# A change to a kernel

A Trainium2 kernel in Tile for eight cores. Each change is traced through the code before it is run; then its result is given, and at the end why.

## The inputs

From the reference program:

~~~python
D_MODEL = 1024
BATCH = 1
SEQ = 512
DEPTH = 2
CTX_LEN = 256
GRID_W = 64
SSD_D_INNER = 2 * D_MODEL
SSD_HEADDIM = 64
SSD_HEADS = SSD_D_INNER // SSD_HEADDIM
SSD_GROUPS = 8
SSD_HPG = SSD_HEADS // SSD_GROUPS
SSD_STATE = 128
SSD_CONV = 5
SSD_CHUNK = 128
SSD_GN = SSD_GROUPS * SSD_STATE
XBC_WIDTH = SSD_D_INNER + 2 * SSD_GN
POOL_WIDTH = D_MODEL
POOL_WINDOWS = (2, 4, 8, 16)
POOL_GROUP = POOL_WIDTH // len(POOL_WINDOWS)
FFN_HIDDEN = -(-(8 * D_MODEL) // (3 * 256)) * 256
IN_COLS = SSD_D_INNER + XBC_WIDTH + 2 * SSD_HEADS + POOL_WIDTH + 2 * D_MODEL
IN_SPLITS = (SSD_D_INNER,
             SSD_D_INNER + XBC_WIDTH,
             SSD_D_INNER + XBC_WIDTH + 2 * SSD_HEADS,
             SSD_D_INNER + XBC_WIDTH + 2 * SSD_HEADS + POOL_WIDTH)
EPS = 1e-6
kernel_name = "hybrid_ssd_pool_dit_block"
_drawn_inputs = setup_float32
def setup_float32(seed: int = 0) -> dict:
    key = jax.random.key(0)
    ks = jax.random.split(key, 24)
    f32 = jnp.float32
    def nrm(k, shape, scale):
        return jax.random.normal(k, shape, f32) * scale
    H = SSD_HEADS
    dt0 = jnp.exp(jax.random.uniform(ks[10], (DEPTH, 2, H), f32, minval=math.log(1e-3), maxval=math.log(1e-1)))
    return {
        "x": nrm(ks[0], (BATCH, SEQ, D_MODEL), 1.0),
        "c": nrm(ks[1], (BATCH, D_MODEL), 1.0),
        "ctx": nrm(ks[2], (BATCH, CTX_LEN, D_MODEL), 1.0),
        "c_ctx": nrm(ks[3], (D_MODEL,), 1.0),
        "w_ada": nrm(ks[4], (DEPTH, D_MODEL, 6 * D_MODEL), 0.5 * D_MODEL ** -0.5),
        "b_ada": nrm(ks[5], (DEPTH, 6 * D_MODEL), 0.02),
        "g_mix": 1.0 + nrm(ks[6], (DEPTH, D_MODEL), 0.05),
        "w_in": nrm(ks[7], (DEPTH, D_MODEL, IN_COLS), D_MODEL ** -0.5),
        "conv_w": nrm(ks[8], (DEPTH, SSD_CONV, XBC_WIDTH), SSD_CONV ** -0.5),
        "conv_b": nrm(ks[9], (DEPTH, XBC_WIDTH), 0.02),
        "dt_bias": dt0 + jnp.log(-jnp.expm1(-dt0)),
        "a_log": jnp.log(jax.random.uniform(ks[11], (DEPTH, 2, H), f32, minval=1.0, maxval=16.0)),
        "d_skip": 1.0 + nrm(ks[12], (DEPTH, 2, H), 0.05),
        "ssd_norm_w": 1.0 + nrm(ks[13], (DEPTH, SSD_D_INNER), 0.05),
        "w_ssd_out": nrm(ks[14], (DEPTH, SSD_D_INNER, D_MODEL), SSD_D_INNER ** -0.5),
        "pool_w": nrm(ks[15], (DEPTH, len(POOL_WINDOWS), POOL_GROUP, POOL_GROUP), POOL_GROUP ** -0.5),
        "pool_scale": 1.0 + nrm(ks[16], (DEPTH, POOL_WIDTH), 0.1),
        "w_pool_out": nrm(ks[17], (DEPTH, POOL_WIDTH, D_MODEL), POOL_WIDTH ** -0.5),
        "w_out": nrm(ks[18], (DEPTH, D_MODEL, D_MODEL), D_MODEL ** -0.5),
        "g_ffn": 1.0 + nrm(ks[19], (DEPTH, D_MODEL), 0.05),
        "w_gate_up": nrm(ks[20], (DEPTH, D_MODEL, 2 * FFN_HIDDEN), D_MODEL ** -0.5),
        "w_down": nrm(ks[21], (DEPTH, FFN_HIDDEN, D_MODEL), FFN_HIDDEN ** -0.5),
        "g_final": 1.0 + nrm(ks[22], (D_MODEL,), 0.05),
    }
def setup_float32(seed=0):
    import zlib
    import numpy as np
    out = dict(_drawn_inputs(seed))
    spreads = {}
    factors = {'ctx': 8.0,
     'c_ctx': 6.357,
     'g_mix': 2.716,
     'conv_b': 8.0,
     'd_skip': 8.0,
     'ssd_norm_w': 4.934,
     'pool_scale': 2.696,
     'g_ffn': 2.734}
    for name, (base, spread) in spreads.items():
        noise = np.random.default_rng([zlib.crc32(name.encode()), seed]).standard_normal(out[name].shape)
        drawn = base * np.exp(spread * noise) if base else spread * noise
        out[name] = __import__('jax').numpy.asarray(drawn.astype(out[name].dtype))
    for name, factor in factors.items():
        out[name] = (out[name] * factor).astype(out[name].dtype)
    return out
def setup_inputs():
    return {k: jnp.asarray(v).astype(jnp.bfloat16) for k, v in setup_float32(0).items()}
~~~

## The kernel

This version passes the check below. Parts that the changes do not touch are left out, as marked.

~~~python
from contextlib import ExitStack
import ml_dtypes
import numpy as np
import concourse.bass as bass
from concourse import mybir
BF = mybir.dt.bfloat16
F32 = mybir.dt.float32
I32 = mybir.dt.int32
A = mybir.AluOpType
F = mybir.ActivationFunctionType
GROUPS = [list(range(8))]
EPS = 1e-6
RSQRT_MAGIC = 1597463007.0
DEPTH = 2
def input_shard_spec():
    m = ("core_a", "core_b", "hbm")
    return {"ctx": (None, m, None), "w_down": (None, m, None)}
def pool_matrix(length, window):
    t = np.arange(length)
    lo = np.clip(t - window // 2, 0, length)
    hi = np.clip(t + window // 2, 0, length)
    s = np.arange(length)[:, None]
    m = ((s >= lo[None]) & (s < hi[None])) / (hi - lo)[None].astype(np.float64)
    return m - np.eye(length)
# ... lines 25 to 30 left out
    ident = np.eye(128, dtype=np.float32)
    ones = np.ones((128, 128), np.float32)
# ... lines 33 to 44 left out
class Unit:
    T = 32
    L = 256
    def __init__(self, name, stream, half):
        self.n = name
        self.half = half
        self.s = stream
class Stream:
    def __init__(self, name, names):
        self.n = name
        self.units = [Unit(u, self, h) for h, u in enumerate(names)]
        self.nu = len(names)
        self.L = 256 * self.nu
        self.T = 32 * self.nu
        self.nch = 2 * self.nu
def kernel(tc, ins, outs):
    nc = tc.nc
    v, sc, pe, gp = nc.vector, nc.scalar, nc.tensor, nc.gpsimd
# ... lines 63 to 65 left out
    X, C = Stream("x", "pq"), Stream("c", "c")
    UC, (UP, UQ) = C.units[0], X.units
    UNITS = (UC, UP, UQ)
    with ExitStack() as es:
        pool = es.enter_context(tc.sbuf_pool(name="sb", bufs=1))
        wk = es.enter_context(tc.sbuf_pool(name="wk", bufs=2))
# ... lines 72 to 74 left out
        def mm():
            return psA.tile([128, 512], F32, name="mm")
        def tp():
            return psT.tile([128, 1024], BF, name="tp")
        def sm():
            return psS.tile([128, 512], F32, name="sm")
        def T_(shape, dt, name, p=pool, **k):
            return p.tile(shape, dt, name=name, **k)
        def exchange(dst, src, sb=None, **kw):
            with tc.collective(replica_groups=GROUPS, shared_outs=[dst], sems=1) as cc:
                inc = cc.remote_dma_broadcast_einops(dst, src, remote_sem=cc.sems[0], **kw)
                cc.wait_inc(cc.sems[0], inc, acquire=[dst])
        def gather(dst, src):
            exchange(dst, src, repeat="R p f -> S p R f")
        def alltoall(dst, src):
            exchange(dst, src, rearrange="R p S f -> S p R f")
        pid = nc.sync.partition_id()
# ... lines 92 to 95 left out
        def wld(out, in_, after=None, depth=DEPTH):
            i = ld(out=out, in_=in_)
            if depth == 0:
                tc.add_manual_dep(i.ins, after.ins.name, sync_dep, reason="load behind")
                return i
            if len(chain) >= depth:
                tc.add_manual_dep(i.ins, chain[-depth].ins.name, sync_dep, reason="bounded weight loads in flight")
            if after is not None:
                tc.add_manual_dep(i.ins, after.ins.name, sync_dep, reason="load behind")
            chain.append(i)
            return i
# ... lines 107 to 127 left out
        def load_ada(l, part):
            src = ins["w_ada"][l].rearrange("(k p) c -> p k c", p=128)
            if part == 0:
                wld(wada_t[:, l, :, 0:256], src[:, :, bass.ds(pid * 256, 256)])
            else:
                for h in range(2):
                    wld(wada_t[:, l, 4 * h:4 * h + 4, 256:768], src[:, 4 * h:4 * h + 4, bass.ds(pid * 512 + 2048, 512)])
        load_ada(0, 0)
        ld(out=xrow[0:32], in_=ins["x"][0][bass.ds(pid * 32, 32)])
        ld(out=xrow[32:64], in_=ins["x"][0][bass.ds(pid * 32 + 256, 32)])
        warm = T_([1, 2], F32, "warm")
        v.memset(warm[:], 0.0)
        sc.activation(warm[:, 1:2], warm[:, 0:1], F.Silu)
        ident, ones = ident_t[:], cons[:, 0]
        M2 = cons[:, 1:3]
        S2 = cons[:, 3:5]
        def load_vectors(after_pool, after_act):
            cw = ins["conv_w"][:, :, :].rearrange("l t c -> (l t) c")
            cb_ = ins["conv_b"][:, :]
            rows = [
                (0, 20, cw[:, bass.ds(gpid * 256, 256)].rearrange("a (b p) -> a b p", p=128)),
                (20, 40, cw[:, 2048:4096].rearrange("a (q w) -> a q w", q=2)[:, :, bass.ds(gpid * 128, 128)]),
# ... lines 150 to 156 left out
            for lo, hi, src in rows:
                i = gl_(out=pack2[lo:hi], in_=src)
                tc.add_manual_dep(i.ins, after_pool.ins.name, sync_dep, reason="behind the first exchange")
            i = gl_(out=pmt[:], in_=pm_d[bass.ds(gpid, 1)].rearrange("o p a b -> p (o a) b"))
            tc.add_manual_dep(i.ins, after_pool.ins.name, sync_dep, reason="behind the first exchange")
            i = al(out=cons[:], in_=cons_d[:, 128:768].rearrange("p (a b) -> p a b", b=128))
            tc.add_manual_dep(i.ins, after_act.ins.name, order_dep, reason="behind the conditioning")
        wi, wgu, wdn, wso, wpo, wou, plw = [], [], [], [], [], [], []
        def load_win(l, after=None):
            w = T_([128, 8, 1160], BF, "wi", tag="wi")
            src = ins["w_in"][l].rearrange("(k p) c -> p k c", p=128)
            def cols(o, base, n, step, parts, **kw):
                k = 8 // parts
                for h in range(parts):
                    wld(w[:, k * h:k * h + k, o:o + n], src[:, k * h:k * h + k, bass.ds(pid * step + base, n)], **kw)
            parts = 1 if l == 0 else 2
            def pd():
                kw = {} if l else {"after": after, "depth": 0}
                for d in range(2):
                    cols(896 + 4 * d, 6144 + 32 * d, 4, 4, 1, **kw)
                cols(768, 6208, 128, 128, parts)
# ... lines 178 to 191 left out
        def load_pool(l, after=None):
            a = T_([128, 4, 2, 256], BF, "plw", tag="plw")
            wld(a[:], ins["pool_w"][l].rearrange("g (b p) o -> p g b o", p=128), after)
            plw.append(a)
            a = T_([128, 8, 1024], BF, "wpo", tag="wpo")
            for h in range(4):
                wld(a[:, 2 * h:2 * h + 2], after=after if h == 0 else None, in_=ins["w_pool_out"][l].rearrange("(k p) c -> p k c", p=128)[:, 2 * h:2 * h + 2])
            wpo.append(a)
        def load_wso(l):
            a = T_([128, 16, 1024], BF, "wso", tag="wso")
            for h in range(8):
                wld(a[:, 2 * h:2 * h + 2], ins["w_ssd_out"][l].rearrange("(k p) c -> p k c", p=128)[:, 2 * h:2 * h + 2])
            wso.append(a)
        def load_wou(l):
            a = T_([128, 8, 1024], BF, "wou", tag="wi")
            for h in range(4):
                wld(a[:, 2 * h:2 * h + 2], ins["w_out"][l].rearrange("(k p) c -> p k c", p=128)[:, 2 * h:2 * h + 2])
            wou.append(a)
        def load_ffn(l):
            a = T_([128, 8, 704], BF, "wgu", tag="wpo")
            src = ins["w_gate_up"][l].rearrange("(k p) c -> p k c", p=128)
            for h in range(2):
                wld(a[:, 4 * h:4 * h + 4, 0:352], src[:, 4 * h:4 * h + 4, bass.ds(pid * 352, 352)])
                wld(a[:, 4 * h:4 * h + 4, 352:704], src[:, 4 * h:4 * h + 4, bass.ds(pid * 352 + 2816, 352)])
            wgu.append(a)
            a = T_([128, 3, 1024], BF, "wdn", tag="wdn")
            wld(a[:, 0:2], ins["w_down"][l][0:256].rearrange("(k p) c -> p k c", p=128))
            wld(a[0:96, 2], ins["w_down"][l][256:352])
            wdn.append(a)
        def rsqrt(ms, shape, scale, name):
            p, f = shape
            val = T_([p, f], F32, name + "_v", wk, tag="rsv%d_%d" % (p, f))
            v.tensor_scalar(out=val[:], in0=ms, scalar1=scale, scalar2=EPS, op0=A.mult, op1=A.add)
            y = T_([p, f], I32, name + "_y", wk, tag="rsy%d_%d" % (p, f))
            v.tensor_scalar(out=y[:], in0=val[:].bitcast(I32), scalar1=-0.5, scalar2=RSQRT_MAGIC, op0=A.mult, op1=A.add)
            cur = y[:].bitcast(F32)
            for n in range(2):
                t = T_([p, f], F32, name + "_t%d" % n, wk, tag="rst%d_%d" % (p, f))
                v.tensor_tensor(out=t[:], in0=cur, in1=cur, op=A.mult)
                v.scalar_tensor_tensor(out=t[:], in0=t[:], scalar=-0.5, in1=val[:], op0=A.mult, op1=A.mult)
                z = T_([p, f], F32, name + "_z%d" % n, wk, tag="rsz%d%d_%d" % (n, p, f))
                v.scalar_tensor_tensor(out=z[:], in0=t[:], scalar=1.5, in1=cur, op0=A.add, op1=A.mult)
                cur = z[:]
            return cur
        hx, mine, xT = {}, {}, {}
        def own_rows(row, n, units, engine):
            sqj = T_([n, 1024], BF, "sqj", wk, tag="gl", bufs=4)
            ssq0 = T_([n, 1], F32, "ssq0_%d" % n)
            if engine is v:
                v.scalar_tensor_tensor(out=sqj[:], in0=row[:], scalar=1.0, in1=row[:], op0=A.mult, op1=A.mult, accum_out=ssq0[:])
            else:
                sc.activation(sqj[:], row[:], F.Square, accum_out=ssq0[:])
            r0 = rsqrt(ssq0[:], (n, 1), 1.0 / 1024, "r0_%d" % n)
            xnr = T_([n, 1024], BF, "xnr_%d" % n, tag="mp_x" if n == 64 else "xdt_c")
            v.tensor_scalar(out=xnr[:], in0=row[:], scalar1=r0, scalar2=None, op0=A.mult)
            t3 = tp()
            for k in range(8):
                pe.transpose(t3[:, n * k:n * k + n], xnr[:, 128 * k:128 * k + 128], ident[0:n, 0:n])
            for u in units:
                m = T_([128, 8, 32], BF, "mine_" + u.n, wk, tag="b_" + u.n)
                v.tensor_copy(m[:], t3[:, 0:8 * n].rearrange("p (k t) -> p k t", k=8)[:, :, 32 * u.half:32 * u.half + 32])
                mine[u.n] = m
        own_rows(crow, 32, C.units, v)
        t1 = tp()
        pe.transpose(t1[:, 0:16], packc[:], ident[0:16, 0:16])
        cs = T_([128, 8, 2], BF, "cs")
        cond = sc.activation(cs[:].rearrange("p k c -> p c k"), t1[:, 0:16].rearrange("p (c k) -> p c k", c=2), F.Silu)
# ... lines 259 to 261 left out
        v.tensor_copy(v1[:], t1[:, 0:12])
        def adaln(l, lo, hi, out):
            ps = sm()
            for j in range(lo, hi):
                for k in range(8):
                    pe.matmul(ps[:, 2 * j:2 * j + 2], lhsT=wada_t[:, l, k, 128 * j:128 * j + 128], rhs=cs[:, k, :], start=k == 0, stop=k == 7)
            row = 2 * l if lo == 0 else 4 + 4 * l
            v.tensor_tensor(out=out, in0=ps[:, 2 * lo:2 * hi].rearrange("p (j c) -> p j c", c=2),
                            in1=v1[:, row:row + hi - lo].unsqueeze(2).to_broadcast([128, hi - lo, 2]), op=A.add)
# ... lines 271 to 278 left out
        with tc.collective(replica_groups=GROUPS, shared_outs=[m0all[:]] + [flat[u.n] for u in UNITS], sems=4) as cc:
            jobs = [(m0all[:], m0[:].rearrange("p j c -> p (j c)"))] + [(flat[u.n], mine[u.n][:].rearrange("p k t -> p (k t)")) for u in UNITS]
            incs = [cc.remote_dma_broadcast_einops(d, q, remote_sem=sem, repeat="R p f -> S p R f") for (d, q), sem in zip(jobs, cc.sems)]
            for (d, q), sem, inc in zip(jobs, cc.sems, incs):
                cc.wait_inc(sem, inc, acquire=[d])
        first = v.tensor_copy(mv[0][:, 0:16], m0all[:].rearrange("p r (j c) -> p (r j) c", c=2))
        t4 = tp()
# ... lines 286 to 289 left out
        for s, row in ((C, crow), (X, xrow)):
# ... lines 291 to 294 left out
            tc.add_manual_dep(i.ins, first.ins.name, sync_dep, reason="behind the first exchange")
# ... lines 296 to 303 left out
        gn = [{}, {}]
# ... lines 305 to 334 left out
        for u in UNITS:
            h = hx[u.n]
            a, b = gn[0]["a1", u.s.n], gn[0]["sh1", u.s.n]
            for k in range(8):
                if k % 3 != 2:
                    last_vmod = v.tensor_scalar(out=h[:, :, k, :], in0=h[:, :, k, :], scalar1=a[:, k:k + 1], scalar2=b[:, k:k + 1], op0=A.mult, op1=A.add)
                else:
                    last_mod = sc.activation(h[:, :, k, :], h[:, :, k, :], F.Identity, scale=a[:, k:k + 1], bias=b[:, k:k + 1])
        negA = T_([128, 2, 8], F32, "negA")
        ne = sc.activation(negA[:], hv[:, 1].rearrange("p l d r -> p l (d r)"), F.Exp)
        tc.add_manual_dep(ne.ins, last_mod.ins.name, order_dep, reason="one table switch")
        v.tensor_scalar(out=negA[:], in0=negA[:], scalar1=-1.0, scalar2=None, op0=A.mult)
        dsk = T_([128, 2, 4], F32, "dsk")
        i = v.tensor_tensor(out=dsk[:], in0=hv[:, 2, :, 0], in1=hv[:, 2, :, 1], op=A.add)
        tc.add_manual_dep(i.ins, last_vmod.ins.name, order_dep, reason="behind the modulation")
        def square(n, w=32):
            sq = T_([128, 8, w], BF, "sq_" + n, wk, tag="b_" + n)
            sc.activation(sq[:], xT[n], F.Square)
            return sq
        def norm_mod(n, sq, gain, shift, name):
            w = 64 if n == "x" else 32
            xg = T_([128, 8, w], F32, "xg_" + n, wk, tag="f_" + n, bufs=1 if n == "x" else 2)
            v.tensor_tensor(out=xg[:], in0=xT[n], in1=gain.unsqueeze(2).to_broadcast([128, 8, w]), op=A.mult)
            ps = sm()
            for k in range(8):
                pe.matmul(ps[:, 0:w], lhsT=ones, rhs=sq[:, k, :], start=k == 0, stop=k == 7)
            r = rsqrt(ps[:, 0:w], (128, w), 1.0 / 1024, name).unsqueeze(1).to_broadcast([128, 8, w])
            m = T_([128, 8, w], BF, "mine_" + n, wk, tag="b_" + n)
            v.tensor_tensor(out=xg[:], in0=xg[:], in1=r, op=A.mult)
            if n == "x":
                mh = m[:].rearrange("p k t -> p (k t)").rearrange("p (h k t) -> p h k t", h=2, k=8)
                for h in range(2):
                    v.tensor_tensor(out=mh[:, h], in0=xg[:, :, 32 * h:32 * h + 32], in1=shift.unsqueeze(2).to_broadcast([128, 8, 32]), op=A.add)
                return [mh[:, 0], mh[:, 1]]
            v.tensor_tensor(out=m[:], in0=xg[:], in1=shift.unsqueeze(2).to_broadcast([128, 8, 32]), op=A.add)
            return m[:]
        def conv_diag(l):
            dg = T_([128, 4, 5, 128], BF, "dg", tag="dg")
            for b in range(4):
                for t in range(5):
                    c = (20 * (b // 2)) + 2 * (5 * l + t) + b % 2
                    gp.tensor_scalar(out=dg[:, b, t], in0=ident, scalar1=vec[:, c:c + 1], scalar2=0.0, op0=A.mult, op1=A.add)
            ds = T_([128, 4, 128], BF, "dskd", tag="dskd")
            for r in range(4):
                gp.tensor_scalar(out=ds[:, r], in0=ident, scalar1=dsk[:, l, r:r + 1], scalar2=0.0, op0=A.mult, op1=A.add)
            return dg, ds
        def new_conv(s):
            up = T_([128, 4, s.L + 4], BF, "up_" + s.n, tag="up_" + s.n)
            xb = T_([128, 4, s.L], BF, "xb_" + s.n, tag="xb_" + s.n)
            gp.memset(up[:, :, 0:2], 0.0)
            gp.memset(up[:, :, s.L + 2:s.L + 4], 0.0)
            return up, xb
        def proj_conv(l, u, up, blocks):
            ps = mm()
            o = 2 + 256 * u.half
            for i, b in enumerate(blocks):
                for k in range(8):
                    pe.matmul(ps[:, 256 * i:256 * i + 256], lhsT=wi[l][:, k, 128 * b:128 * b + 128], rhs=hx[u.n][:, :, k, :], start=k == 0, stop=k == 7)
            n = len(blocks)
            (v.tensor_copy if blocks[0] else sc.copy)(up[:, blocks[0]:blocks[0] + n, o:o + 256], ps[:, 0:256 * n].rearrange("p (b t) -> p b t", b=n))
        def conv_taps(l, s, up, xb, dg, b):
            ps = mm()
            for t in range(5):
                pe.matmul(ps[:, 0:s.L], lhsT=dg[:, b, t], rhs=up[:, b, t:t + s.L], start=t == 0, stop=t == 4)
            sc.activation(xb[:, b], ps[:, 0:s.L], F.Silu, bias=vec[:, 40 + 4 * (b // 2) + 2 * l + b % 2:41 + 4 * (b // 2) + 2 * l + b % 2])
        def proj_gates(l, s):
            s2 = T_([128, 8, 3, s.nu, 32], BF, "s2_" + s.n, tag="s2_" + s.n)
            for q in range(2):
                ps = mm()
                for u in s.units:
                    for k in range(8):
                        pe.matmul(ps[:, 256 * u.half:256 * u.half + 256], lhsT=wi[l][:, k, 904 + 128 * q:1032 + 128 * q],
                                  rhs=hx[u.n][:, :, k, :], start=k == 0, stop=k == 7)
                sc.activation(s2[:, :, 1 + q].rearrange("p r h t -> p h r t"), ps[:, 0:s.L].rearrange("p (h r t) -> p h r t", h=s.nu, r=8), F.Tanh, scale=0.5)
            return s2
        def new_pd(s, want_pool):
            raw = T_([128, 2, s.nch, 4], F32, "dtr_" + s.n, wk)
            pu = T_([128, s.nch, 128], BF, "pu_" + s.n, tag="pu_" + s.n) if want_pool else None
            return raw, pu
        def tokens_mm(ps, l, s, c, lo, n):
            u = s.units[c // 2]
            for k in range(8):
                for q in range(4):
                    pe.matmul(ps[32 * q:32 * q + 32, 0:n], lhsT=hx[u.n][:, 4 * (c % 2) + q, k, :], rhs=wi[l][:, k, lo:lo + n],
                              start=k == 0, stop=k == 7, skip_group_check=True)
        def proj_pd(l, s, raw, pu, c):
            lo = 768 if pu is not None else 896
            n = 904 - lo
            ps = mm()
            tokens_mm(ps, l, s, c, lo, n)
            done = v.tensor_tensor(out=raw[:, :, c], in0=ps[:, n - 8:n].rearrange("p (d r) -> p d r", d=2), in1=hv[:, 0, l], op=A.add)
            if pu is not None:
                v.tensor_copy(pu[:, c], ps[:, 0:128])
            return done
        def new_z(s):
            return T_([128, s.nch, 256], BF, "zs_" + s.n, tag="zs_" + s.n)
        def proj_z(l, s, zs, c):
            ps = mm()
            tokens_mm(ps, l, s, c, 512, 256)
            sc.activation(zs[:, c], ps[:, 0:256], F.Silu)
# ... lines 435 to 483 left out
        def new_tok(s, full):
            tok = T_([128, s.nch, 384], BF, "tok_" + s.n, tag="tok_" + s.n)
            xd = T_([128, s.nch, 2, 256], BF, "xd_" + s.n, tag="xd_" + s.n)
            xdt = T_([128, s.nch, 2, 256], BF, "xdt_" + s.n, tag="xdt_" + s.n) if full else None
            return tok, xd, xdt
        def tokens(s, c, xb, tok, xd, xdt, dt, e2, eng=None):
            t = tp()
            for b in range(3):
# ... lines 492 to 525 left out
        def weights(s, c, xb, e):
            cs_ = slice(128 * c, 128 * c + 128)
            cb = sm()
            pe.matmul(cb[:, 0:128], lhsT=xb[:, 2, cs_], rhs=xb[:, 3, cs_], start=True, stop=True)
            cbm = T_([128, 2, 128], BF, "cbm", wk)
            v.tensor_tensor(out=cbm[:], in0=cb[:, 0:128].unsqueeze(1).to_broadcast([128, 2, 128]), in1=M2, op=A.mult)
            wt = T_([128, 2, 4, 128], BF, "wt", wk, tag="gl", bufs=4)
            v.tensor_tensor(out=wt[:], in0=e[:, c].unsqueeze(1).to_broadcast([128, 2, 4, 128]),
                            in1=cbm[:].unsqueeze(2).to_broadcast([128, 2, 4, 128]), op=A.mult)
            return wt
        def intra(u, wts, tok, xdt, ds):
            y = mm()
            for j in range(2):
                c = 2 * u.half + j
                for r in range(4):
                    o = y[:, 256 * j + 64 * r:256 * j + 64 * r + 64]
                    pe.matmul(o, lhsT=ds[:, r], rhs=tok[:, c, 64 * r:64 * r + 64], start=j == 0 and r == 0, stop=False, skip_group_check=True)
                    for d in range(2):
                        pe.matmul(o, lhsT=wts[c][:, d, r], rhs=xdt[:, c, d, 64 * r:64 * r + 64], start=False, stop=False, skip_group_check=True)
            return y
        def inter(u, xb, e1, sin, after=None):
            out = []
            for j in range(2):
                c = 2 * u.half + j
                yi = mm()
                pe.matmul(yi[:], lhsT=xb[:, 3, 128 * c:128 * c + 128], rhs=sin[:, c], start=True, stop=True)
                ti = T_([128, 2, 4, 64], BF, "ti", wk, bufs=3)
                t_ = v.tensor_tensor(out=ti[:], in0=yi[:].rearrange("p (d r q) -> p d r q", d=2, r=4),
                                in1=e1[:, :, c, :].unsqueeze(3).to_broadcast([128, 2, 4, 64]), op=A.mult)
                if after is not None:
                    tc.add_manual_dep(t_.ins, after.ins.name, order_dep, reason="first half first")
                out.append(ti)
            return out
        def gated(u, y, tis, zs):
            ssq = T_([128, 2], F32, "ssq_" + u.n, wk)
            yz = T_([128, 2, 256], BF, "yz_" + u.n, tag="yz_" + u.n)
            for j in range(2):
                for d in range(2):
                    pe.matmul(y[:, 256 * j:256 * j + 256], lhsT=ident, rhs=tis[j][:, d], start=False, stop=j == 1 and d == 1, skip_group_check=True)
            v.tensor_tensor(out=yz[:].rearrange("p c f -> p (c f)"), in0=y[:], in1=zs[:, 2 * u.half:2 * u.half + 2].rearrange("p c f -> p (c f)"), op=A.mult)
            jk = T_([128, 2, 256], BF, "jk", wk, bufs=1)
            sc.activation(jk[:, 0], yz[:, 0], F.Square, accum_out=ssq[:, 0:1])
            v.scalar_tensor_tensor(out=jk[:, 1], in0=yz[:, 1], scalar=1.0, in1=yz[:, 1], op0=A.mult, op1=A.mult, accum_out=ssq[:, 1:2])
            r = rsqrt(ssq[:], (128, 2), 1.0 / 256, "gr" + u.n)
            yn = T_([128, 2, 256], BF, "yn", wk)
            for j in range(2):
                last = v.tensor_scalar(out=yn[:, j], in0=yz[:, j], scalar1=r[:, j:j + 1], scalar2=None, op0=A.mult)
            return yn, last
        def send_y(l, u, yn, d3):
            t = tp()
            for b in range(2):
                for j in range(2):
                    pe.transpose(t[:, 256 * b + 128 * j:256 * b + 128 * j + 128], yn[:, j, 128 * b:128 * b + 128], ident)
            s3 = T_([128, 8, 2, 32], BF, "s3_" + u.n, tag="s3_" + u.n)
            for b in range(2):
                src = t[:, 256 * b:256 * b + 256].rearrange("p (r t) -> p r t", r=8)
                w = vec[:, 48 + 2 * l + b:49 + 2 * l + b]
                if b == 0:
                    v.tensor_scalar(out=s3[:, :, b], in0=src, scalar1=w, scalar2=None, op0=A.mult)
                else:
                    sc.activation(s3[:, :, b], src, F.Copy, scale=w)
            alltoall(d3[:, u.half], s3[:].rearrange("p r q t -> p r (q t)"))
        def new_d3(s):
            return T_([128, s.nu, 8, 64], BF, "d3_" + s.n, tag="d3_" + s.n)
        def pool_mix(l, s, d2):
            dd = d2[:].rearrange("p r (q t) -> p r q t", q=3)
            ps = mm()
            for g_ in range(4):
                for o in range(2):
                    i = 2 * g_ + o
                    for b in range(2):
                        pe.matmul(ps[:, s.T * i:s.T * i + s.T], lhsT=plw[l][:, g_, b, 128 * o:128 * o + 128], rhs=dd[:, 2 * g_ + b, 0, :], start=b == 0, stop=b == 1)
            p2 = T_([128, 8, s.T], BF, "p2_" + s.n, wk, bufs=1)
            v.tensor_tensor(out=p2[:], in0=ps[:, 0:8 * s.T].rearrange("p (k t) -> p k t", k=8),
                            in1=vec[:, 76 + 8 * l:84 + 8 * l].unsqueeze(2).to_broadcast([128, 8, s.T]), op=A.mult)
            return p2
        def pool_out(l, s, d2, p2):
            dd = d2[:].rearrange("p r (q t) -> p r q t", q=3)
            ps = mm()
            for nb in range(8):
                for k in range(8):
                    pe.matmul(ps[:, s.T * nb:s.T * nb + s.T], lhsT=wpo[l][:, k, 128 * nb:128 * nb + 128], rhs=p2[:, k], start=k == 0, stop=k == 7)
            mp = T_([128, 8, s.T], F32, "mp_" + s.n, tag="mp_" + s.n)
            v.scalar_tensor_tensor(out=mp[:], in0=dd[:, :, 2], scalar=1.0, in1=ps[:, 0:8 * s.T].rearrange("p (k t) -> p k t", k=8), op0=A.add, op1=A.mult)
            return mp
        def mix_a(l, n, lo, w, d2, d3, mp):
            dd = d2[:].rearrange("p r (q t) -> p r q t", q=3)[:, :, :, lo:lo + w]
            h0 = lo // 32
            ps = mm()
            for nb in range(8):
                for k in range(16):
                    pe.matmul(ps[:, w * nb:w * nb + w], lhsT=wso[l][:, k, 128 * nb:128 * nb + 128],
                              rhs=d3[:, h0:h0 + w // 32, k // 2, 32 * (k % 2):32 * (k % 2) + 32], start=k == 0, stop=k == 15)
            ms = T_([128, 8, w], F32, "ms_" + n, wk, tag="f_" + n, bufs=1 if n == "x" else 2)
            v.scalar_tensor_tensor(out=ms[:], in0=dd[:, :, 1], scalar=1.0, in1=ps[:, 0:8 * w].rearrange("p (k t) -> p k t", k=8), op0=A.add, op1=A.mult)
            mx = T_([128, 8, w], BF, "mx_" + n, wk, tag="b_" + n)
            v.tensor_tensor(out=mx[:], in0=ms[:], in1=mp[:, :, lo:lo + w], op=A.add)
            return mx
        def mix_b(l, n, s, mx):
            w = 64 if n == "x" else 32
            ps = mm()
            for nb in range(8):
                for k in range(8):
                    pe.matmul(ps[:, w * nb:w * nb + w], lhsT=wou[l][:, k, 128 * nb:128 * nb + 128], rhs=mx[:, k], start=k == 0, stop=k == 7)
            resid(l, n, s, "ga1", ps)
            return square(n, w)
        def mix_c(l, n, s, sq):
            return norm_mod(n, sq, gn[l]["a2", s.n][:], gn[l]["sh2", s.n], "n2" + n)
        def share(u, m):
            h = T_([128, 8, 8, 32], BF, "hx_" + u.n, tag="hx_" + u.n)
            gather(h[:].rearrange("p r k t -> p r (k t)"), m.rearrange("p k t -> p (k t)"))
            return h
        def resid(l, n, s, which, ps):
            w = 64 if n == "x" else 32
            tm = T_([128, 8, w], F32, "tm_" + n, wk, tag="f_" + n, bufs=1 if n == "x" else 2)
            v.tensor_tensor(out=tm[:], in0=ps[:, 0:8 * w].rearrange("p (k t) -> p k t", k=8),
                            in1=gn[l][which, s.n].unsqueeze(2).to_broadcast([128, 8, w]), op=A.mult)
            v.tensor_tensor(out=xT[n], in0=xT[n], in1=tm[:], op=A.add)
        ACT_TAG = {"c": "xb_c", "p": "tok_x", "q": "zs_x"}
        S4_TAG = {"c": "dg", "p": "xd_x", "q": "xdt_x"}
        def new_act(u):
            return T_([128, 3, 256], BF, "act_" + u.n, tag=ACT_TAG[u.n])
        def ffn_up(l, h2, act, blocks):
            for fb in blocks:
                w = 128 if fb < 2 else 96
                ps = mm()
                for i, o in ((0, 0), (256, 352)):
                    for k in range(8):
                        pe.matmul(ps[0:w, i:i + 256], lhsT=wgu[l][:, k, o + 128 * fb:o + 128 * fb + w], rhs=h2[:, :, k, :], start=k == 0, stop=k == 7)
                sg = T_([128, 256], BF, "sg", wk)
                sc.activation(sg[0:w], ps[0:w, 0:256], F.Silu)
                v.tensor_tensor(out=act[0:w, fb], in0=sg[0:w], in1=ps[0:w, 256:512], op=A.mult)
        def new_s4(u):
            return T_([128, 8, 8, 32], BF, "s4_" + u.n, tag=S4_TAG[u.n])
        def ffn_down(l, act, s4, blocks):
            for nb in blocks:
                ps = mm()
                for j in range(2):
                    for fb in range(3):
                        w = 128 if fb < 2 else 96
                        pe.matmul(ps[:, 256 * j:256 * j + 256], lhsT=wdn[l][0:w, fb, 128 * (nb + j):128 * (nb + j) + 128], rhs=act[0:w, fb], start=fb == 0, stop=fb == 2)
                (v.tensor_copy if nb % 4 else sc.copy)(s4[:, :, nb:nb + 2].rearrange("p r j t -> p j r t"), ps[:].rearrange("p (j r t) -> p j r t", j=2, r=8))
        def ffn_send(u, s4):
            d4 = T_([128, 8, 256], BF, "d4_" + u.n, tag="hx_" + u.n)
            alltoall(d4[:], s4[:].rearrange("p r k t -> p r (k t)"))
            return d4
        def ffn_sum(l, u, d4, more=True):
            ps = mm()
            for r in range(8):
                pe.matmul(ps[:, 0:256], lhsT=ident, rhs=d4[:, r], start=r == 0, stop=r == 7)
            resid(l, u.n, u.s, "ga2", ps)
            return square(u.n) if more else None
        def next_norm(u, sq):
            return norm_mod(u.n, sq, gn[1]["a1", u.s.n][:], gn[1]["sh1", u.s.n], "n1" + u.n)
        def next_share(u, m):
            hx[u.n] = share(u, m)
        def final_norm(n, lo, w):
            x = res["x"][:, :, lo // 32, lo % 32:lo % 32 + w]
            sq = T_([128, 8, 4, w], BF, "sqf_" + n, tag="edec_x")
            sc.activation(sq[:], x.unsqueeze(2).to_broadcast([128, 8, 4, w]), F.Square)
            m = T_([128, 2, 4, w], BF, "mf_" + n, wk, tag="b_x")
            v.tensor_tensor(out=m[:].rearrange("p j q t -> p q j t"), in0=x.rearrange("p (q j) t -> p q j t", j=2),
                            in1=vec[:, 68:76].rearrange("p (q j) -> p q j", j=2).unsqueeze(3).to_broadcast([128, 4, 2, w]), op=A.mult)
            ps = sm()
            for k in range(8):
                pe.matmul(ps[0:4 * w, 0:1], lhsT=sq[:, k].rearrange("p q t -> p (q t)"), rhs=ones[:, 0:1], start=k == 0, stop=k == 7)
            t = tp()
            for j in range(2):
                pe.transpose(t[0:4 * w, 128 * j:128 * j + 128], m[:, j].rearrange("p q t -> p (q t)"), ident)
            r = rsqrt(ps[0:4 * w, 0:1], (4 * w, 1), 1.0 / 1024, "nf" + n)
            fo = T_([4 * w, 256], BF, "fo" + n, tag="s3_" + ("p" if n == "p" else "q"))
            v.tensor_scalar(out=fo[:], in0=t[0:4 * w, 0:256], scalar1=r, scalar2=None, op0=A.mult)
            return fo
        def final_share(n, lo, w, fo):
            fa = T_([4 * w, 8, 256], BF, "fa" + n, tag="hx_" + ("p" if n == "p" else "q"))
            gather(fa[:], fo[:])
            rows = outs[0][0].rearrange("(h r t) (q w) -> h q t r w", h=2, r=8, q=4)[lo // 32, :, lo % 32:lo % 32 + w]
            for q in range(4):
                (nc.scalar if q % 2 else nc.sync).dma_start(out=rows[q], in_=fa[w * q:w * q + w])
        def half_down(l, act, s4, t0):
            av = act[:].rearrange("p f (r t) -> p f r t", r=8)[:, :, :, t0:t0 + 16]
            for nb in range(0, 8, 4):
                ps = mm()
                for j in range(4):
                    for fb in range(3):
                        w = 128 if fb < 2 else 96
                        pe.matmul(ps[:, 128 * j:128 * j + 128], lhsT=wdn[l][0:w, fb, 128 * (nb + j):128 * (nb + j) + 128], rhs=av[0:w, fb], start=fb == 0, stop=fb == 2)
                src = ps[:].rearrange("p (j r t) -> p j r t", j=4, r=8)
                for j, eng in ((0, sc.copy), (2, v.tensor_copy)):
                    eng(s4[:, :, nb + j:nb + j + 2].rearrange("p r j t -> p j r t"), src[:, j:j + 2])
        def half_send(n, s4):
            d4 = T_([128, 8, 128], BF, "d4" + n, tag="edec_c" if n == "q0" else "dg")
            alltoall(d4[:], s4.rearrange("p r k t -> p r (k t)"))
            return d4
        def half_sum(l, lo, d4):
            ps = mm()
            for r in range(8):
                pe.matmul(ps[:, 0:128], lhsT=ident, rhs=d4[:, r], start=r == 0, stop=r == 7)
            x = res["x"][:, :, lo // 32, lo % 32:lo % 32 + 16]
            tm = T_([128, 8, 16], F32, "tm16", wk, tag="f_p")
            v.tensor_tensor(out=tm[:], in0=ps[:, 0:128].rearrange("p (k t) -> p k t", k=8),
                            in1=gn[l]["ga2", "x"].unsqueeze(2).to_broadcast([128, 8, 16]), op=A.mult)
            v.tensor_tensor(out=x, in0=x, in1=tm[:], op=A.add)
        def last_ffn(l, h2):
            act = new_act(UP)
            ffn_up(l, h2["p"], act, (0, 1, 2))
            s4 = new_s4(UP)
            ffn_down(l, act, s4, (0, 2, 4, 6))
            d4 = ffn_send(UP, s4)
            act = new_act(UQ)
            ffn_up(l, h2["q"], act, (0, 1, 2))
            s4 = new_s4(UQ)[:].rearrange("p r k t -> p (r k t)").rearrange("p (h r k t) -> p h r k t", h=2, r=8, k=8)
            s4 = [s4[:, h] for h in range(2)]
            ffn_sum(l, UP, d4, False)
            half_down(l, act, s4[0], 0)
            d0 = half_send("q0", s4[0])
            fp = final_norm("p", 0, 32)
            half_down(l, act, s4[1], 16)
            d1 = half_send("q1", s4[1])
            half_sum(l, 32, d0)
            final_share("p", 0, 32, fp)
            f0 = final_norm("q0", 32, 16)
            half_sum(l, 48, d1)
            final_share("q0", 32, 16, f0)
            f1 = final_norm("q1", 48, 16)
            final_share("q1", 48, 16, f1)
        PEQ = {mybir.EngineType.PE}
        def mixer0():
            l = 0
            raw, pu, up, xb, dec, e, zs, tk, d2, d3, sin, y, s2, mp = ({} for _ in range(14))
            state = [None, None]
            for s in (C, X):
                raw[s.n], pu[s.n] = new_pd(s, True)
                up[s.n], xb[s.n] = new_conv(s)
                zs[s.n] = new_z(s)
                tk[s.n] = new_tok(s, True)
            for b in ((0, 1), (2, 3)):
                proj_conv(l, UC, up["c"], b)
            proj_conv(l, UP, up["x"], (0, 1))
            for c in range(2):
                proj_pd(l, C, raw["c"], pu["c"], c)
            for c in range(4):
                proj_pd(l, X, raw["x"], pu["x"], c)
            t4 = tp()
            pe.transpose(t4[:, 0:92], pack2[:], ident[0:92, 0:92])
            v.tensor_copy(vec[:], t4[:, 0:92])
            dg, ds = conv_diag(l)
# ... lines 773 to 801 left out
            for c in (0, 3, 1, 2):
                tokens(X, c, xb["x"], *tk["x"], dec["x"][0], dec["x"][3], v if c < 2 else gp)
            yn, _ = gated(UC, y["c"], tis, zs["c"])
            for c in range(2, 4):
                proj_z(l, X, zs["x"], c)
            sin["x"] = states(X, tk["x"][0], tk["x"][1], dec["x"][4], state, True)
            d3["c"] = new_d3(C)
# ... lines 809 to 813 left out
            mp["c"] = pool_out(l, C, d2["c"], p2)
            return xb, wt, tk, ds, dec, sin, zs, d2, d3, mp
        def finish_mixer(l, xb, wt, tk, ds, dec, sin, zs, d2, d3, mp):
            h2 = {}
            xbx, e1, tok, xdt = xb["x"], dec["x"][2], tk["x"][0], tk["x"][2]
            d3["x"] = new_d3(X)
            yp = intra(UP, wt["x"], tok, xdt, ds)
            tp_ = inter(UP, xbx, e1, sin["x"])
            yq = intra(UQ, wt["x"], tok, xdt, ds)
            np_, last = gated(UP, yp, tp_, zs["x"])
            tq = inter(UQ, xbx, e1, sin["x"], last)
            if l == 0:
                mxc = mix_a(l, "c", 0, 32, d2["c"], d3["c"], mp["c"])
                send_y(l, UP, np_, d3["x"])
                nq, _ = gated(UQ, yq, tq, zs["x"])
                sqc = mix_b(l, "c", C, mxc)
                p2 = pool_mix(l, X, d2["x"])
                send_y(l, UQ, nq, d3["x"])
                h2["c"] = share(UC, mix_c(l, "c", C, sqc))
                mp["x"] = pool_out(l, X, d2["x"], p2)
                load_ffn(l)
                mxx = mix_a(l, "x", 0, 64, d2["x"], d3["x"], mp["x"])
                act = new_act(UC)
                ffn_up(l, h2["c"], act, (0,))
                sqx = mix_b(l, "x", X, mxx)
                ffn_up(l, h2["c"], act, (1,))
                ms = mix_c(l, "x", X, sqx)
                for u in X.units:
                    h2[u.n] = share(u, ms[u.half])
                ffn_up(l, h2["c"], act, (2,))
                s4 = new_s4(UC)
                ffn_down(l, act, s4, (0, 2, 4, 6))
                return h2, (UC, ffn_send(UC, s4))
            p2 = pool_mix(l, X, d2["x"])
            nq, _ = gated(UQ, yq, tq, zs["x"])
            send_y(l, UP, np_, d3["x"])
            mp["x"] = pool_out(l, X, d2["x"], p2)
            load_ffn(l)
            send_y(l, UQ, nq, d3["x"])
            mxp = mix_a(l, "p", 0, 32, d2["x"], d3["x"], mp["x"])
            sqp = mix_b(l, "p", X, mxp)
            mxq = mix_a(l, "q", 32, 32, d2["x"], d3["x"], mp["x"])
            mp_ = mix_c(l, "p", X, sqp)
            h2["p"] = share(UP, mp_)
            sqq = mix_b(l, "q", X, mxq)
            h2["q"] = share(UQ, mix_c(l, "q", X, sqq))
            return h2
        def mixer1_ctx():
            l = 1
            dg, ds = conv_diag(l)
            raw, up, xb, tk = ({} for _ in range(4))
            raw["c"], _ = new_pd(C, False)
            up["c"], xb["c"] = new_conv(C)
            tk["c"] = new_tok(C, False)
            for c in range(2):
                proj_pd(l, C, raw["c"], None, c)
            proj_conv(l, UC, up["c"], (0, 1))
            proj_conv(l, UC, up["c"], (2,))
            dec = {"c": decays(l, C, raw["c"], False)}
            for b in range(3):
                conv_taps(l, C, up["c"], xb["c"], dg, b)
            return dg, ds, raw, up, xb, tk, dec
        def mixer1(dg, ds, raw, up, xb, tk, dec):
            l = 1
            pu, e, zs, d2, d3, sin, s2 = ({} for _ in range(7))
            state = [None, None]
            raw["x"], pu["x"] = new_pd(X, True)
# ... lines 881 to 909 left out
            return xb, wt, tk, ds, dec, sin, zs, d2, d3, {}
        def ffn(l, units, h2, prev, norm, send, between):
            for u in units:
                act = new_act(u)
# ... lines 914 to 939 left out
~~~

## The check

Each version is built for the chip and then run in the instruction-level simulator with its race detector on. The run must end, and the outputs must be finite and agree with the reference within bounds. A version can fail by a data race, a semaphore race, a deadlock, NaN or inf, wrong values, a read of memory that it has not written, or a refusal by the build. The simulator fills memory that was never written with NaN and refuses most reads of bytes that still belong to an earlier tile. Tile gives a tile its slot at its first write; tiles of one tag take their slots in the order in which the code first writes them, while other ready work may be reordered; a deadlock over slots is found when the kernel is built.

## Change 1, to the kernel above

~~~diff
--- before.py
+++ after.py
@@ -137,6 +137,8 @@
         ld(out=xrow[32:64], in_=ins["x"][0][bass.ds(pid * 32 + 256, 32)])
         warm = T_([1, 2], F32, "warm")
         v.memset(warm[:], 0.0)
+        epst = T_([128, 1], F32, "epst")
+        v.memset(epst[:], EPS)
         sc.activation(warm[:, 1:2], warm[:, 0:1], F.Silu)
         ident, ones = ident_t[:], cons[:, 0]
         M2 = cons[:, 1:3]
@@ -233,6 +235,16 @@
                 v.scalar_tensor_tensor(out=z[:], in0=t[:], scalar=1.5, in1=cur, op0=A.add, op1=A.mult)
                 cur = z[:]
             return cur
+        def prime(f):
+            d = T_([1, 1], F32, "prime", wk)
+            sc.activation(d[:], warm[:, 0:1], f)
+        def root(ms, shape, scale, name):
+            p, f = shape
+            s = T_([p, f], F32, name + "_s", wk, tag="rsv%d_%d" % (p, f))
+            sc.activation(s[:], ms, F.Sqrt, scale=scale, bias=epst[0:p, 0:1])
+            y = T_([p, f], F32, name + "_r", wk, tag="rst%d_%d" % (p, f))
+            v.reciprocal(y[:], s[:])
+            return y[:]
         hx, mine, xT = {}, {}, {}
         def own_rows(row, n, units, engine):
             sqj = T_([n, 1024], BF, "sqj", wk, tag="gl", bufs=4)
@@ -351,14 +363,14 @@
             sq = T_([128, 8, w], BF, "sq_" + n, wk, tag="b_" + n)
             sc.activation(sq[:], xT[n], F.Square)
             return sq
-        def norm_mod(n, sq, gain, shift, name):
+        def norm_mod(n, sq, gain, shift, name, inv=rsqrt):
             w = 64 if n == "x" else 32
             xg = T_([128, 8, w], F32, "xg_" + n, wk, tag="f_" + n, bufs=1 if n == "x" else 2)
             v.tensor_tensor(out=xg[:], in0=xT[n], in1=gain.unsqueeze(2).to_broadcast([128, 8, w]), op=A.mult)
             ps = sm()
             for k in range(8):
                 pe.matmul(ps[:, 0:w], lhsT=ones, rhs=sq[:, k, :], start=k == 0, stop=k == 7)
-            r = rsqrt(ps[:, 0:w], (128, w), 1.0 / 1024, name).unsqueeze(1).to_broadcast([128, 8, w])
+            r = inv(ps[:, 0:w], (128, w), 1.0 / 1024, name).unsqueeze(1).to_broadcast([128, 8, w])
             m = T_([128, 8, w], BF, "mine_" + n, wk, tag="b_" + n)
             v.tensor_tensor(out=xg[:], in0=xg[:], in1=r, op=A.mult)
             if n == "x":
@@ -556,7 +568,7 @@
                     tc.add_manual_dep(t_.ins, after.ins.name, order_dep, reason="first half first")
                 out.append(ti)
             return out
-        def gated(u, y, tis, zs):
+        def gated(u, y, tis, zs, inv=rsqrt):
             ssq = T_([128, 2], F32, "ssq_" + u.n, wk)
             yz = T_([128, 2, 256], BF, "yz_" + u.n, tag="yz_" + u.n)
             for j in range(2):
@@ -566,7 +578,7 @@
             jk = T_([128, 2, 256], BF, "jk", wk, bufs=1)
             sc.activation(jk[:, 0], yz[:, 0], F.Square, accum_out=ssq[:, 0:1])
             v.scalar_tensor_tensor(out=jk[:, 1], in0=yz[:, 1], scalar=1.0, in1=yz[:, 1], op0=A.mult, op1=A.mult, accum_out=ssq[:, 1:2])
-            r = rsqrt(ssq[:], (128, 2), 1.0 / 256, "gr" + u.n)
+            r = inv(ssq[:], (128, 2), 1.0 / 256, "gr" + u.n)
             yn = T_([128, 2, 256], BF, "yn", wk)
             for j in range(2):
                 last = v.tensor_scalar(out=yn[:, j], in0=yz[:, j], scalar1=r[:, j:j + 1], scalar2=None, op0=A.mult)
@@ -630,7 +642,7 @@
             resid(l, n, s, "ga1", ps)
             return square(n, w)
         def mix_c(l, n, s, sq):
-            return norm_mod(n, sq, gn[l]["a2", s.n][:], gn[l]["sh2", s.n], "n2" + n)
+            return norm_mod(n, sq, gn[l]["a2", s.n][:], gn[l]["sh2", s.n], "n2" + n, root if n != "x" else rsqrt)
         def share(u, m):
             h = T_([128, 8, 8, 32], BF, "hx_" + u.n, tag="hx_" + u.n)
             gather(h[:].rearrange("p r k t -> p r (k t)"), m.rearrange("p k t -> p (k t)"))
@@ -679,29 +691,29 @@
             return norm_mod(u.n, sq, gn[1]["a1", u.s.n][:], gn[1]["sh1", u.s.n], "n1" + u.n)
         def next_share(u, m):
             hx[u.n] = share(u, m)
-        def final_norm(n, lo, w):
+        def final_rows(lo, w, sq, m):
             x = res["x"][:, :, lo // 32, lo % 32:lo % 32 + w]
-            sq = T_([128, 8, 4, w], BF, "sqf_" + n, tag="edec_x")
-            sc.activation(sq[:], x.unsqueeze(2).to_broadcast([128, 8, 4, w]), F.Square)
-            m = T_([128, 2, 4, w], BF, "mf_" + n, wk, tag="b_x")
-            v.tensor_tensor(out=m[:].rearrange("p j q t -> p q j t"), in0=x.rearrange("p (q j) t -> p q j t", j=2),
+            sc.activation(sq, x, F.Square)
+            v.tensor_tensor(out=m.rearrange("p j t q -> p q j t"), in0=x.rearrange("p (q j) t -> p q j t", j=2),
                             in1=vec[:, 68:76].rearrange("p (q j) -> p q j", j=2).unsqueeze(3).to_broadcast([128, 4, 2, w]), op=A.mult)
-            ps = sm()
+        def final_tiles(n):
+            sq = T_([128, 8, 32], BF, "sqf_" + n, wk, tag="b_c")
+            m = T_([128, 2, 32, 4], BF, "mf_" + n, wk, tag="b_x")
+            return sq, m, sm(), tp()
+        def final_mm(sq, m, ps, t, lo, w):
             for k in range(8):
-                pe.matmul(ps[0:4 * w, 0:1], lhsT=sq[:, k].rearrange("p q t -> p (q t)"), rhs=ones[:, 0:1], start=k == 0, stop=k == 7)
-            t = tp()
+                pe.matmul(ps[4 * lo:4 * lo + 4 * w, 0:1], lhsT=sq[:, k, lo:lo + w].unsqueeze(2).to_broadcast([128, w, 4]), rhs=ones[:, 0:1], start=k == 0, stop=k == 7)
             for j in range(2):
-                pe.transpose(t[0:4 * w, 128 * j:128 * j + 128], m[:, j].rearrange("p q t -> p (q t)"), ident)
-            r = rsqrt(ps[0:4 * w, 0:1], (4 * w, 1), 1.0 / 1024, "nf" + n)
-            fo = T_([4 * w, 256], BF, "fo" + n, tag="s3_" + ("p" if n == "p" else "q"))
-            v.tensor_scalar(out=fo[:], in0=t[0:4 * w, 0:256], scalar1=r, scalar2=None, op0=A.mult)
+                pe.transpose(t[4 * lo:4 * lo + 4 * w, 128 * j:128 * j + 128], m[:, j, lo:lo + w].rearrange("p t q -> p (t q)"), ident)
+        def final_scale(n, ps, t):
+            r = root(ps[:, 0:1], (128, 1), 1.0 / 1024, "nf" + n)
+            fo = T_([128, 256], BF, "fo" + n, tag="s3_" + n)
+            v.tensor_scalar(out=fo[:], in0=t[:, 0:256], scalar1=r, scalar2=None, op0=A.mult)
             return fo
-        def final_share(n, lo, w, fo):
-            fa = T_([4 * w, 8, 256], BF, "fa" + n, tag="hx_" + ("p" if n == "p" else "q"))
-            gather(fa[:], fo[:])
-            rows = outs[0][0].rearrange("(h r t) (q w) -> h q t r w", h=2, r=8, q=4)[lo // 32, :, lo % 32:lo % 32 + w]
-            for q in range(4):
-                (nc.scalar if q % 2 else nc.sync).dma_start(out=rows[q], in_=fa[w * q:w * q + w])
+        def final_out(half, fa):
+            rows = outs[0][0][256 * half:256 * half + 256].rearrange("(r t) (q w) -> (t q) r w", r=8, q=4)
+            for i, eng in ((0, nc.sync), (1, nc.scalar)):
+                eng.dma_start(out=rows[:, 4 * i:4 * i + 4], in_=fa[:, 4 * i:4 * i + 4])
         def half_down(l, act, s4, t0):
             av = act[:].rearrange("p f (r t) -> p f r t", r=8)[:, :, :, t0:t0 + 16]
             for nb in range(0, 8, 4):
@@ -713,10 +725,6 @@
                 src = ps[:].rearrange("p (j r t) -> p j r t", j=4, r=8)
                 for j, eng in ((0, sc.copy), (2, v.tensor_copy)):
                     eng(s4[:, :, nb + j:nb + j + 2].rearrange("p r j t -> p j r t"), src[:, j:j + 2])
-        def half_send(n, s4):
-            d4 = T_([128, 8, 128], BF, "d4" + n, tag="edec_c" if n == "q0" else "dg")
-            alltoall(d4[:], s4.rearrange("p r k t -> p r (k t)"))
-            return d4
         def half_sum(l, lo, d4):
             ps = mm()
             for r in range(8):
@@ -733,22 +741,35 @@
             ffn_down(l, act, s4, (0, 2, 4, 6))
             d4 = ffn_send(UP, s4)
             act = new_act(UQ)
-            ffn_up(l, h2["q"], act, (0, 1, 2))
-            s4 = new_s4(UQ)[:].rearrange("p r k t -> p (r k t)").rearrange("p (h r k t) -> p h r k t", h=2, r=8, k=8)
-            s4 = [s4[:, h] for h in range(2)]
+            ffn_up(l, h2["q"], act, (0, 1))
+            fp, fq = final_tiles("p"), final_tiles("q")
             ffn_sum(l, UP, d4, False)
-            half_down(l, act, s4[0], 0)
-            d0 = half_send("q0", s4[0])
-            fp = final_norm("p", 0, 32)
-            half_down(l, act, s4[1], 16)
-            d1 = half_send("q1", s4[1])
-            half_sum(l, 32, d0)
-            final_share("p", 0, 32, fp)
-            f0 = final_norm("q0", 32, 16)
-            half_sum(l, 48, d1)
-            final_share("q0", 32, 16, f0)
-            f1 = final_norm("q1", 48, 16)
-            final_share("q1", 48, 16, f1)
+            ffn_up(l, h2["q"], act, (2,))
+            prime(F.Sqrt)
+            final_rows(0, 32, fp[0][:], fp[1][:])
+            s4 = T_([128, 2, 8, 8, 16], BF, "s4_q", tag=S4_TAG["q"])
+            half_down(l, act, s4[:, 0], 0)
+            final_mm(*fp, 0, 32)
+            fo = {"p": final_scale("p", *fp[2:])}
+            half_down(l, act, s4[:, 1], 16)
+            d0 = T_([128, 8, 128], BF, "d4q0", tag="edec_c")
+            d1 = T_([128, 8, 128], BF, "d4q1", tag="dg")
+            fa = {n: T_([128, 8, 256], BF, "fa" + n, tag="hx_" + n) for n in "pq"}
+            with tc.collective(replica_groups=GROUPS, shared_outs=[d0[:], d1[:], fa["p"][:]], sems=3) as cc:
+                jobs = [(d0[:], s4[:, 0].rearrange("p r k t -> p r (k t)"), {"rearrange": "R p S f -> S p R f"}),
+                        (d1[:], s4[:, 1].rearrange("p r k t -> p r (k t)"), {"rearrange": "R p S f -> S p R f"}),
+                        (fa["p"][:], fo["p"][:], {"repeat": "R p f -> S p R f"})]
+                incs = [cc.remote_dma_broadcast_einops(d, src, remote_sem=sem, **kw) for (d, src, kw), sem in zip(jobs, cc.sems)]
+                for (d, _, _), sem, inc in zip(jobs, cc.sems, incs):
+                    cc.wait_inc(sem, inc, acquire=[d])
+            for i, d4 in ((0, d0), (1, d1)):
+                half_sum(l, 32 + 16 * i, d4)
+                final_rows(32 + 16 * i, 16, fq[0][:, :, 16 * i:16 * i + 16], fq[1][:, :, 16 * i:16 * i + 16])
+                final_mm(*fq, 16 * i, 16)
+            fo["q"] = final_scale("q", *fq[2:])
+            final_out(0, fa["p"])
+            gather(fa["q"][:], fo["q"][:])
+            final_out(1, fa["q"])
         PEQ = {mybir.EngineType.PE}
         def mixer0():
             l = 0
@@ -820,12 +841,13 @@
             yp = intra(UP, wt["x"], tok, xdt, ds)
             tp_ = inter(UP, xbx, e1, sin["x"])
             yq = intra(UQ, wt["x"], tok, xdt, ds)
-            np_, last = gated(UP, yp, tp_, zs["x"])
+            prime(F.Sqrt)
+            np_, last = gated(UP, yp, tp_, zs["x"], root)
             tq = inter(UQ, xbx, e1, sin["x"], last)
             if l == 0:
                 mxc = mix_a(l, "c", 0, 32, d2["c"], d3["c"], mp["c"])
                 send_y(l, UP, np_, d3["x"])
-                nq, _ = gated(UQ, yq, tq, zs["x"])
+                nq, _ = gated(UQ, yq, tq, zs["x"], root)
                 sqc = mix_b(l, "c", C, mxc)
                 p2 = pool_mix(l, X, d2["x"])
                 send_y(l, UQ, nq, d3["x"])
@@ -845,7 +867,7 @@
                 ffn_down(l, act, s4, (0, 2, 4, 6))
                 return h2, (UC, ffn_send(UC, s4))
             p2 = pool_mix(l, X, d2["x"])
-            nq, _ = gated(UQ, yq, tq, zs["x"])
+            nq, _ = gated(UQ, yq, tq, zs["x"], root)
             send_y(l, UP, np_, d3["x"])
             mp["x"] = pool_out(l, X, d2["x"], p2)
             load_ffn(l)
@@ -857,6 +879,7 @@
             h2["p"] = share(UP, mp_)
             sqq = mix_b(l, "q", X, mxq)
             h2["q"] = share(UQ, mix_c(l, "q", X, sqq))
+            prime(F.Silu)
             return h2
         def mixer1_ctx():
             l = 1
~~~

### Trace

1. The hunks in order.
- `epst` [128,1] F32, set by `v.memset`.
- `prime(f)`: a one-element activation of `warm[:, 0:1]` into a `wk` tile. `root`: Sqrt, then reciprocal, on tags `rsv*` and `rst*`.
- `norm_mod` and `gated` take `inv`; `mix_c` uses `root` except for "x".
- `final_norm` and `final_share` become `final_rows`, `final_tiles`, `final_mm`, `final_scale` and `final_out`. Tags are `b_c`, `b_x`, `s3_p`, `s3_q`, plus one `sm()` and one `tp()` per half.
- `half_send` goes. `last_ffn` puts two all-to-alls and a gather in one collective with `sems=3`, into `edec_c`, `dg` and `hx_p`; a separate gather fills `hx_q`.
- `finish_mixer` calls `prime` and passes `root` to `gated`.

2. `root` operands. `sc.activation(s[:], ms, F.Sqrt, scale=scale, bias=epst[0:p, 0:1])` has p = 128 in every call, and all 128 partitions of `epst` are set to 1e-6 once. Input is PSUM or SBUF, which ScalarE may read; output is SBUF F32. The Trainium skill's ScalarE page gives func(scale·in + bias), so this is sqrt(ms/1024 + eps), and the reciprocal follows on VectorE as that page advises. The sums are of squares, so the argument is at least 1e-6: no division by zero. Is Sqrt accurate enough? A measured maximum of 58 ULP is far below bf16 rounding. Closed by those numbers.

3. Table sets. Silu, Tanh, Sqrt and Square alternate. Each activation names its function and the build inserts loads, so `prime` is only a hint. It reads `warm[:, 0:1]`, set to 0.0 by `v.memset(warm[:], 0.0)`; sqrt(0) and silu(0) are 0. Its tile is written and never read, and two slots rotate. Nothing waits on its value.

4. Lifetimes in `root`. `y` sits in `rst128_2` or `rst128_32` with two `wk` slots. In `gated`, `r` is read by the two `yn` scalings; in `norm_mod`, by one multiplication. Could the UQ call reuse the slot too early? The second call takes the other slot, and a third waits for the release that follows those reads. No read of `r` depends on a later root, so no cycle arises.

5. Final layout, first half. `final_rows(0, 32, ...)` squares x [128,8,32] into `sq`, and writes `m` as [p,j,t,q] through "p j t q -> p q j t": shape [128,4,2,32], matching both inputs. With k = 2q+j, `m[p,j,t,q]` holds feature 256q+128j+p of token t. The transpose of `m[:, j, 0:32]` flattened (t q) lands at partition 4t+q, columns 128j..128j+127. So `fo[4t+q, 128j+p]` is feature 256q + (128j+p). For partition 127: t = 31, q = 3, features 768..1023. Right.

6. Sum of squares. `sq[:, k, lo:lo+w].unsqueeze(2).to_broadcast([128, w, 4])` is a stationary operand with free dims (w,4), inner step 0. Column 4t+q is token t's squares, so row 4t+q of `ps` gets token t's sum over eight k; that matches step 5. Is an unflattened `lhsT` legal? It has 4w = 128 or 64 columns, its partitions are dim 0, and later dims are element steps, which the SBUF page allows for a TensorE operand. The Trainium skill does not forbid a zero step; whether the builder insists on two dims is not shown. A small residue of risk remains.

7. Second half in two pieces. i = 0 writes `ps[0:64, 0:1]`, i = 1 `ps[64:128, 0:1]`, both in one bank with their own start at k = 0 and stop at k = 7. Does the second start destroy the first sum? The PSUM page says the clear covers the quadrants written and changes bits, not data: quadrants 2 and 3 only. The first group has also ended. The base 64 with 64 columns is an allowed column tile. The transposes fill `t[0:64]` then `t[64:128]`, columns 0..255, unit step and even length, so the pair-wise 2-byte writes land right. `final_scale` reads exactly `ps[:, 0:1]` and `t[:, 0:256]`, all written by then.

8. Slots of the final tiles. `final_tiles("p")` and `("q")` precede their writes; slots are taken at first write. The order is p's `sq`, `m`, `ps`, `t`, then q's. With even one PSUM slot, q's first write at `final_mm(*fq, 0, 16)` needs only p's `final_scale`, which does not need q. `b_c` and `b_x` have two slots; 512 B per tile fits their existing [128,8,32] and [128,8,64] sizes. No circle.

9. `s4_q`: [128,2,8,8,16] BF is 4096 B, the size of `xdt_x`'s [128,4,2,256]. `half_down` gets `s4[:, 0]` of [128,8,8,16], and nb = 0 and 4 with j = 0 and 2 write k pairs 0-1, 2-3, 4-5, 6-7 in full. Block 2 of `act` is written by the moved `ffn_up(..., (2,))` before `half_down` reads `act[0:96]`. The unwritten rows 96..127 of that block are not read, since `av[0:w, fb]` has w = 96.

10. The merged collective. The three jobs use semaphores 0, 1 and 2, each with its own `inc` and wait: no wait is fed by another job. Destinations are `d0` and `d1`, 2048 B each, and `fa["p"]`, 4096 B, in `hx_p`. The earlier tile there is `d4_p`, read by `ffn_sum(l, UP, ...)`. Could another core write `fa["p"]` too soon? `fa["p"]` is in `shared_outs`, the declared form of the first exchange with four outputs. All sends are made before any wait, and their sources (`s4`, `fo["p"]`) need nothing from this collective. So no cross-core circle follows. All-to-all and repeat in one block are separate calls, each with its own destination shape.

11. Output. `final_out` views 256 rows as "(r t) (q w) -> (t q) r w": t steps 1024, q steps 256, four q make one t, so (t q) merges at step 256 with 128 entries; r steps 32768. Partition 4t+q of `fa` at source r goes to token 256·half + 32r + t, columns 256q..256q+255, agreeing with step 5. The queues write r 0..3 and 4..7, disjoint. `fa["p"]` is acquired before the read, and `fa["q"]` by its own gather. `hx_q`'s former tile `h2["q"]` was last read by `ffn_up`.

12. Residual order and space. `half_sum(l, 32)` and `(l, 48)` update t 0..15 and 16..31 of half 1, and `final_rows` reads the same slices after them. `fo` tiles are 512 B in 1024 B `s3` tags. New SBUF is a few small tiles, while `sqf` leaves `edec_x`. The total cannot be formed, but growth is tiny.

13. Weighing. No certain fault was found. The riskiest new access is the two-part fill of one `ps` bank, closed by disjoint quadrants and `start=k == 0` per part. What remains is the builder's view of the broadcast `lhsT` and of the mixed collective. The forecast is a pass, with a build refusal the likeliest alternative.

Verdict before the run: it passes the check (chance of passing: 79 in 100).

### Result

The version was refused by the build.

~~~text
AssertionError: matmul: the stationary operand (lhsT) lowers to [[256, 128], [1, 32], [0, 4]], which must be a [K, M] pattern with exactly one free dimension (got 3 dims including the partition dim); slice or rearrange lhsT so its free dims merge (the compiler back end: "RHS AP can only have one free dimension")
~~~

## Trying a fix

Step 6 left open whether the builder insists on two dims; the message says it does. `final_tiles` makes `sq` [128, 8, 32], a row of 256 elements. In `final_mm(*fp, 0, 32)` the slice `sq[:, k, lo:lo+w]` is [1, 32], and `.unsqueeze(2).to_broadcast([128, w, 4])` adds [0, 4]. Steps 1 and 0 cannot merge into one free dimension. The q calls, [1, 16] and [0, 4], have the same fault. A repair can supply each square four times in (t q) order. Repeating on the input side of the Square activation does this, as the old `final_norm` did with q outermost; `sq` then needs 2048 B, which `edec_x` held before. Token-major order keeps row 4t+q paired with `m`, and both q pieces contiguous.

~~~diff
--- before.py
+++ after.py
@@ -694,14 +694,14 @@
         def final_rows(lo, w, sq, m):
             x = res["x"][:, :, lo // 32, lo % 32:lo % 32 + w]
-            sc.activation(sq, x, F.Square)
+            sc.activation(sq, x.unsqueeze(3).to_broadcast([128, 8, w, 4]), F.Square)
             v.tensor_tensor(out=m.rearrange("p j t q -> p q j t"), in0=x.rearrange("p (q j) t -> p q j t", j=2),
                             in1=vec[:, 68:76].rearrange("p (q j) -> p q j", j=2).unsqueeze(3).to_broadcast([128, 4, 2, w]), op=A.mult)
         def final_tiles(n):
-            sq = T_([128, 8, 32], BF, "sqf_" + n, wk, tag="b_c")
+            sq = T_([128, 8, 32, 4], BF, "sqf_" + n, tag="edec_x")
             m = T_([128, 2, 32, 4], BF, "mf_" + n, wk, tag="b_x")
             return sq, m, sm(), tp()
         def final_mm(sq, m, ps, t, lo, w):
             for k in range(8):
-                pe.matmul(ps[4 * lo:4 * lo + 4 * w, 0:1], lhsT=sq[:, k, lo:lo + w].unsqueeze(2).to_broadcast([128, w, 4]), rhs=ones[:, 0:1], start=k == 0, stop=k == 7)
+                pe.matmul(ps[4 * lo:4 * lo + 4 * w, 0:1], lhsT=sq[:, k, lo:lo + w].rearrange("p t q -> p (t q)"), rhs=ones[:, 0:1], start=k == 0, stop=k == 7)
             for j in range(2):
                 pe.transpose(t[4 * lo:4 * lo + 4 * w, 128 * j:128 * j + 128], m[:, j, lo:lo + w].rearrange("p t q -> p (t q)"), ident)
~~~

Each `lhsT` is now one run of 4w elements, 128 or 64, so the assertion holds and row 4t+q still gets token t's sum. `edec_x` does not grow. With one slot there, q's first write waits for p's eight matmuls, which stand earlier in the code and need nothing from q, so no circle arises. The merged collective, the PSUM slots in the left-out lines and the fill from partition 64 have not been run yet and could hide a second fault. Chance of passing: 80 in 100.

The patched version passed the check.

The run confirms that a stored, flattened `sq` is accepted and that the check passes; it was not run on a chip. The patch cures the fault, and the three edits were only tested together. It gives up the two rotating slots of `b_c`: q's first square now waits for p's eight matmuls on the one slot of `edec_x`, and each square is stored four times. A second tag of 2048 B, such as `mp_x`, last read in `mix_a`, could hold q's tile instead.

## Why change 1 failed

In a plain matmul (no DoubleRow) the stationary operand has one free dimension beside its partitions, so its free dims must merge into a single [step, count] pair. The rule comes from the message, which quotes the compiler back end. Before the change, `final_norm` kept these lines within it: the activation stored the four copies, and `sq[:, k].rearrange("p q t -> p (q t)")` read them as one run.

On a chip. The build refuses this version, so no program exists and nothing reaches a chip.

The trace in hindsight. Step 6 went wrong. It reached the exact operand, asked "Is an unflattened `lhsT` legal?", and argued from "later dims are element steps, which the SBUF page allows for a TensorE operand". That page describes how an operand's dims address memory; how many free dims the build accepts in `lhsT` is a separate rule, which the message states. Step 6 left the builder's view open, and step 13 still forecast a pass.

The printed code offered a strong clue. The removed `final_norm` flattened its stored copies, and the neighbouring transposes flatten their input too. The other printed stationary operands are plain slices with one free dim. Only the new line broadcasts its `lhsT`.

Step 6's "that matches step 5" was right about which row receives which token's sum, but that concerns values and says nothing of whether the operand can be built. Step 2 misread its page in passing: for Rsqrt the ScalarE page advises the VectorE reciprocal first and the Sqrt after it, while `root` does them in the other order; the values agree, so this did not matter here. Its formula with ms/1024 also does not hold for `gated`, which passes `1.0 / 256`; the bound of 1e-6 on the argument holds all the same. Step 4 left out `rst128_1`, the tag that `final_scale` uses through `root`; it has two slots as well and is taken only twice by these calls.

To carry over. When a change gives a matmul a new `lhsT` view, by a slice, a rearrange or a broadcast, write out its [step, count] pairs and check that the free dims merge into one. A trailing zero step after a unit step, both with counts above 1, does not merge.
